# A change to a kernel

A Trainium2 kernel in raw Bass. Each change is traced through the code before it is run; then its result is given, and at the end why.

## The inputs

From the reference program:

~~~python
D_MODEL = 2048
BATCH = 1
SEQ = 256
DEPTH = 2
CHUNK = 64
NORM_EPS = 1e-6
MLSTM_HEADS = 4
MLSTM_DQK = 128
MLSTM_DV = 256
GATE_SOFTCAP = 15.0
RET_HEADS = 4
RET_DK = 256
RET_DV = 256
ROPE_BASE = 10000.0
GDN_QK_HEADS = 16
GDN_V_HEADS = 32
GDN_DK = 128
GDN_DV = 128
CONV_WIDTH = 4
D_FF = -(-8 * D_MODEL // (3 * 256)) * 256
MLSTM_QK_W = MLSTM_HEADS * MLSTM_DQK
MLSTM_V_W = MLSTM_HEADS * MLSTM_DV
RET_QK_W = RET_HEADS * RET_DK
RET_V_W = RET_HEADS * RET_DV
L0_SPLITS = [MLSTM_QK_W, MLSTM_QK_W, MLSTM_V_W, MLSTM_V_W, 2 * MLSTM_HEADS,
             RET_QK_W, RET_QK_W, RET_V_W, RET_V_W]
L0_IN_W = sum(L0_SPLITS)
L0_MIX_W = MLSTM_V_W + RET_V_W
GDN_QK_W = GDN_QK_HEADS * GDN_DK
GDN_V_W = GDN_V_HEADS * GDN_DV
GDN_CONV_C = 2 * GDN_QK_W + GDN_V_W
L1_SPLITS = [GDN_CONV_C, GDN_V_W, GDN_V_HEADS, GDN_V_HEADS]
L1_IN_W = sum(L1_SPLITS)
kernel_name = 'hybrid_mlstm_retention_gdn_trunk'
_drawn_inputs = setup_inputs
def setup_inputs(seed: int = 0) -> dict:
    key = jax.random.key(seed)
    ks = jax.random.split(key, 32)
    f32 = jnp.float32
    def dense(k, fan_in, fan_out):
        return jax.random.normal(k, (fan_in, fan_out), f32) * (fan_in ** -0.5)
    def gain(k, n):
        return 1.0 + 0.02 * jax.random.normal(k, (n,), f32)
    x = jax.random.normal(ks[0], (BATCH, SEQ, D_MODEL), f32)
    positions = jnp.broadcast_to(jnp.arange(SEQ, dtype=jnp.int32)[None, :], (BATCH, SEQ))
    i_bias = 0.1 * jax.random.normal(ks[1], (MLSTM_HEADS,), f32)
    f_bias = jnp.linspace(3.0, 6.0, MLSTM_HEADS, dtype=f32) + 0.1 * jax.random.normal(ks[2], (MLSTM_HEADS,), f32)
    dt = jnp.exp(jax.random.uniform(ks[3], (GDN_V_HEADS,), f32, minval=math.log(1e-3), maxval=math.log(1e-1)))
    return {
        'x': x,
        'positions': positions,
        'l0_norm_mix': gain(ks[4], D_MODEL),
        'l0_w_in': dense(ks[5], D_MODEL, L0_IN_W),
        'l0_gate_bias': jnp.concatenate([i_bias, f_bias]),
        'l0_mlstm_norm': gain(ks[6], MLSTM_V_W),
        'l0_w_out': dense(ks[7], L0_MIX_W, D_MODEL),
        'l0_norm_ffn': gain(ks[8], D_MODEL),
        'l0_w_gate': dense(ks[9], D_MODEL, D_FF),
        'l0_w_up': dense(ks[10], D_MODEL, D_FF),
        'l0_w_down': dense(ks[11], D_FF, D_MODEL),
        'l1_norm_mix': gain(ks[12], D_MODEL),
        'l1_w_in': dense(ks[13], D_MODEL, L1_IN_W),
        'l1_conv_w': jax.random.normal(ks[14], (CONV_WIDTH, GDN_CONV_C), f32) * (CONV_WIDTH ** -0.5),
        'l1_a_log': jnp.log(jax.random.uniform(ks[15], (GDN_V_HEADS,), f32, minval=1.0, maxval=16.0)),
        'l1_dt_bias': dt + jnp.log(-jnp.expm1(-dt)),
        'l1_gdn_norm': gain(ks[16], GDN_DV),
        'l1_w_out': dense(ks[17], GDN_V_W, D_MODEL),
        'l1_norm_ffn': gain(ks[18], D_MODEL),
        'l1_w_gate': dense(ks[19], D_MODEL, D_FF),
        'l1_w_up': dense(ks[20], D_MODEL, D_FF),
        'l1_w_down': dense(ks[21], D_FF, D_MODEL),
        'final_norm': gain(ks[22], D_MODEL),
    }
def setup_inputs(seed=0):
    import zlib
    import numpy as np
    out = dict(_drawn_inputs(seed))
    spreads = {}
    factors = {'l0_mlstm_norm': 6.029,
     'l0_norm_ffn': 3.506,
     'l1_norm_mix': 3.893,
     'l1_gdn_norm': 6.219,
     'l1_norm_ffn': 14.561,
     'final_norm': 8.017}
    for name, (base, spread) in spreads.items():
        noise = np.random.default_rng([zlib.crc32(name.encode()), seed]).standard_normal(out[name].shape)
        drawn = base * np.exp(spread * noise) if base else spread * noise
        out[name] = __import__('jax').numpy.asarray(drawn.astype(out[name].dtype))
    for name, factor in factors.items():
        out[name] = (out[name] * factor).astype(out[name].dtype)
    return out
~~~

## The kernel

This version passes the check below. Parts that the changes do not touch are left out, as marked.

~~~python
from contextlib import ExitStack
import numpy as np
import concourse.bass as bass
from concourse import mybir
F32 = mybir.dt.float32
F32R = mybir.dt.float32r
I32 = mybir.dt.int32
ALU = mybir.AluOpType
ACT = mybir.ActivationFunctionType
AX = mybir.AxisListType
P = 128
SEQ, D = 256, 2048
M = SEQ // P
KT = D // P
# ... lines 15 to 22 left out
CW = 4
ROUNDS = 4
LEAF = 32
HQ, HV = QKH // ROUNDS, VH // ROUNDS
# ... lines 27 to 81 left out
MLSTM_HEAD = ["rows", "d_psum", "d_max", "d_exp", "s_psum", "s_prod", "st_psum", "st_copy", "num_psum", "num_div"]
# ... lines 83 to 97 left out
Z_GATED = [146, 149, 164, 167, 173, 181, 189]
GDN_GATE_STEPS = ["raw", "exp", "log1p", "sums", "sums_exp", "neg"]
# ... lines 100 to 105 stand in the diff
    return lambda r, step: r * len(steps) + at[step]
D_AT = counts(0, 1)
TOK_AT = counts(K, V0, Q, V1)
GRAM_AT = counts("kk", "kq")
ROOT_AT = counts("k", "q")
LEAF_AT = counts("T", "TT")
LEVEL_PSUM = counts("q32_0", "q32_1", "T32_0", "T32_1", "q64_0", "q64_1", "TT64_0", "TT64_1")
LEVEL_COPY = counts("q32_0", "q32_1", "q64_0", "q64_1")
LEVEL_SUB = counts("T32_0", "T32_1", "TT64_0", "TT64_1")
END_PSUM = counts("vn0", "s", "o0", "ks", "qs", "vn1", "o1")
END_ACT = counts("vn0", "s", "qs", "vn1")
END_DVE = counts("o0", "rhs1", "o1")
def build(nc, A, out):
    with ExitStack() as ctx:
        def sb(name, shape, dt=F32):
            return ctx.enter_context(nc.sbuf_tensor(name, shape, dt))
        def sem(name):
            return ctx.enter_context(nc.semaphore(name))
# ... lines 124 to 129 left out
        hT_hi = sb("hT_hi", [P, KT, SEQ], F32R)
        hT_lo = sb("hT_lo", [P, KT, SEQ], F32R)
        const = sb("const", [P, CONST_W])
        gains = sb("gains", [P, 4, KT])
        ssq = sb("ssq", [P, M, 4])
        mean = sb("mean", [P, M])
        rms = sb("rms", [P, M])
        rstd = sb("rstd", [P, M])
        epsc = sb("epsc", [P, 2])
# ... lines 139 to 150 left out
        KB = 1024
# ... lines 152 to 188 left out
        kkm = at(72 * KB, [P, M, HQ, P])
# ... lines 190 to 193 left out
        lead = at(84 * KB, [P, LEAF, LEAF])
        leaf_t = at(88 * KB, [P, LEAF, LEAF // 2])
        diag = at(90 * KB, [P, M * HV, LEAF])
        leaf_T = at(84 * KB, [P, M * HV, LEAF])
        leaf_TT = at(86 * KB, [P, M * HV, LEAF])
        Q32 = at(88 * KB, [P, M, HV, LEAF])
# ... lines 200 to 203 left out
        o_dram = nc.dram_tensor("o_rounds", (SEQ, VH * GD), F32, kind="Internal").ap()
# ... lines 205 to 208 left out
        oT_hi = at(0, [P, 2 * KT, SEQ], F32R)
        oT_lo = at(32 * KB, [P, 2 * KT, SEQ], F32R)
        fgain = nc.alloc_sbuf_tensor_at("fgain", [P, D], F32, offset=hT_at)
# ... lines 212 to 217 stand in the diff
        hi_done = sem("hi_done")
        lo_done = sem("lo_done")
# ... lines 220 to 224 left out
        eps_set = sem("eps_set")
        xs_copied = sem("xs_copied")
# ... lines 227 to 232 stand in the diff
        rstd_done = sem("rstd_done")
# ... lines 234 to 243 left out
        gate_step = sem("gate_step")
        conv_tr = sem("conv_tr")
        conv_tap = sem("conv_tap")
        conv_sum = sem("conv_sum")
        conv_silu = sem("conv_silu")
        tok_tr = sem("tok_tr")
        tok_copy = sem("tok_copy")
        lam_set = sem("lam_set")
        d_psum = sem("d_psum")
        d_exp = sem("d_exp")
        eat_psum = sem("eat_psum")
        et_copy = sem("et_copy")
# ... lines 256 to 268 left out
        lev_sub = sem("lev_sub")
        end_psum = sem("end_psum")
        end_act = sem("end_act")
# ... lines 272 to 277 left out
        o_loaded = [sem(f"o_loaded{r}") for r in range(ROUNDS - 1)]
# ... lines 279 to 289 left out
        def l0_slots(mixer, w):
            if w in L0_SLOTS:
# ... lines 292 to 298 stand in the diff
        flat = lambda t: t.rearrange("p a b -> p (a b)")
        quarter = lambda b: slice(b * LEAF, (b + 1) * LEAF)
# ... lines 301 to 303 left out
        conv_out = (qkT[:, 4:8], vT, qkT[:, 0:4], vT)
        block = ctx.enter_context(nc.Block())
        @block.sync
        def _(sp):
# ... lines 308 to 328 left out
            sp.dma_start(gains[:], A["gains"].rearrange("p (n k) -> p n k", n=4)).then_inc(first_in, 16)
# ... lines 330 to 364 left out
            for b, col in enumerate(l1_cols):
                if b == 1:
# ... lines 367 to 369 left out
                    sp.dma_start(conv_w[:], A["conv"].rearrange("p (c w) -> p c w", w=CW)).then_inc(l1_const, 16)
# ... lines 371 to 390 left out
        def _(pool):
# ... lines 392 to 398 left out
                    nc.gpsimd.tensor_tensor(lam[:, c], C["after"].unsqueeze(1).to_broadcast([P, HV, P]),
                                            of_round(1, r, c).unsqueeze(2).to_broadcast([P, HV, P]), ALU.mult
                                            ).then_inc(lam_set, 1)
            def gdn(r):
                pool.wait_ge(a_set, D_AT(r, 1))
                nc.gpsimd.memset(TT[:], 0.0).then_inc(tt_zero, 1)
                pool.wait_ge(eat_psum, D_AT(r, 1))
# ... lines 406 to 412 left out
                pool.wait_ge(tok_copy, TOK_AT(r, K))
# ... lines 414 to 417 left out
                if r < ROUNDS - 1:
                    pool.wait_ge(lev_psum, LEVEL_PSUM(r, "TT64_1"))
# ... lines 420 to 425 left out
            pool.wait_ge(gate_step, GATE_AT["log1p"])
# ... lines 427 to 434 left out
        def _(pe):
# ... lines 436 to 494 left out
            def residual_phase(name, hi, lo, transposed, tiles=range(64), last_f=None, between=None):
                done = 4 * (NORM_OF[name] - 1)
                def xt(i, b):
                    def f():
                        pe.wait_ge(acc_read[1 - b], i + (BLOCK0[name] // 2 + b))
                        pe.wait_ge(xlo_done, i * 2 + (done + b + 3))
                        transposes(xs_tile, aux[0], 4).then_inc(xt_ready, 1)
# ... lines 502 to 505 left out
                if transposed:
                    pe.wait_ge(xlo_done, done + 4 + 3)
            def last_x_block(name):
                def between(w):
                    if w == 1:
                        pe.wait_ge(acc_read[1], BLOCK0[name] // 2 + 2)
                        transposes(xs_tile, aux[0], 4).then_inc(xt_ready, 1)
                    if w == 5:
                        pe.wait_ge(xlo_done, 4 * (NORM_OF[name] + 1))
# ... lines 515 to 598 left out
            def gdn_gates():
                pe.wait_ge(gate_step, GATE_AT["log1p"])
                la = gate_t[:, 1, :]
                nc.tensor.matmul(aux4[2][:, 0:64], C["upto"], la, start=True, stop=True)
                nc.tensor.matmul(aux4[3][:, 0:64], C["after"], la, start=True, stop=True).then_inc(gate_step, 1)
            def gdn(r, s):
                def conv_transposes(b, to):
                    pe.wait_ge(acc_read[b % 2], (BLOCK0["l1"] + 4 * r + b) // 2 + 1)
                    transposes(lambda m, t: qkv[:, m, b * NB + t * P:b * NB + (t + 1) * P], to, 4).then_inc(conv_tr, 1)
                def token_major(b, to):
                    pe.wait_ge(conv_silu, TOK_AT(r, b))
                    for m in range(M):
                        for t in range(4):
                            mm = nc.tensor.transpose(to[:, m * NB + t * P:m * NB + (t + 1) * P],
                                                     conv_out[b][:, t, tokens(m)], ident)
                    mm.then_inc(tok_tr, 1)
                def decays(c, to):
                    pe.wait_ge(lam_set, D_AT(r, c))
                    for n in range(2):
                        mm = nc.tensor.matmul(to[:, n * NB:(n + 1) * NB], C["upto"], flat(lam[:, c, 4 * n:4 * n + 4, :]),
                                              start=True, stop=True)
                    mm.then_inc(d_psum, 1)
                def decays_turned(c, to):
                    pe.wait_ge(d_exp, D_AT(r, c))
                    for h in range(HV):
                        mm = nc.tensor.transpose(to[:, head(h)], EA[:, c, h, :], ident)
                    mm.then_inc(eat_psum, 1)
# ... lines 626 to 639 left out
                def level_q(c, to):
                    for h in range(HV):
                        for b in (0, 2):
                            mm = nc.tensor.matmul(to[quarter(b), h * LEAF:(h + 1) * LEAF], A_[quarter(b + 1), c, h, quarter(b)],
                                                  TT[quarter(b + 1), c, h, quarter(b + 1)], start=True, stop=True)
                    mm.then_inc(lev_psum, 1)
                def level_t(c, to):
                    for h in range(HV):
                        for b in (0, 2):
                            nc.tensor.matmul(to[quarter(b), 256 + h * LEAF:256 + (h + 1) * LEAF], T[quarter(b), c, h, quarter(b)],
                                             Q32[quarter(b), c, h, :], start=True, stop=True)
                        mm = nc.tensor.matmul(to[quarter(1), h * LEAF:(h + 1) * LEAF], Q32[quarter(0), c, h, :],
# ... lines 652 to 654 left out
                    quarters(to, lambda h: A_[HALF:, c, h, 0:HALF], lambda h: TT[HALF:, c, h, HALF:])
                def last_tt(c, to):
# ... lines 657 to 690 stand in the diff
                halves = [aux[1][:, c * NB:(c + 1) * NB] for c in range(M)]
                if s == 23:
                    pe.wait_ge(et_copy, D_AT(r, 1))
# ... lines 694 to 696 left out
                if s == 24:
                    pe.wait_ge(conv_sum, TOK_AT(r, Q))
                    token_major(Q, aux[0])
# ... lines 700 to 703 left out
                if s == 25:
                    pe.wait_ge(tok_copy, TOK_AT(r, Q))
                    products(0, aux[0])
                if s == 26:
                    pe.wait_ge(gram_mask, GRAM_AT(r, "kq"))
                    conv_transposes(V1, aux[0])
                if s == 27:
                    for c in range(M):
                        pe.wait_ge(lev_sub, LEVEL_SUB(r, f"T32_{c}"))
# ... lines 713 to 717 left out
                if s == 30:
                    pe.wait_ge(conv_sum, TOK_AT(r, V1))
                    token_major(V1, aux[0])
                if s == 32:
                    pe.wait_ge(lev_sub, LEVEL_SUB(r, "TT64_0"))
                    pe.wait_ge(tok_copy, TOK_AT(r, V1))
                    per_head(aux[0], lambda h: TT[:, 0, h, :], lambda h: v_tok[h // 4][:, 0, h % 4, :]).then_inc(end_psum, 1)
                vn = lambda c: lambda h: o_r[:, c, head(h)]
                if s == 33:
                    pe.wait_ge(k_tail_set, r + 1)
                    pe.wait_ge(end_act, END_ACT(r, "vn0"))
# ... lines 729 to 734 stand in the diff
                    per_head(aux[0], lambda h: qkT[:, 4 + h // 2, tokens(1)], lambda h: St[:, h, :]).then_inc(end_psum, 1)
# ... lines 736 to 740 left out
                if s == 36:
                    pe.wait_ge(end_act, END_ACT(r, "vn1"))
                    per_head(aux[1], lambda h: ET[:, 1, h, :], vn(1)).then_inc(end_psum, 1)
            pe.wait_ge(first_in, 16 * 2)
            def first_transposes(n):
                pe.wait_ge(x_in[n], 16)
                if n >= 2:
                    pe.wait_ge(xlo_done, n - 1)
                transposes(lambda m, t: x[:, m, n * NB + t * P:n * NB + (t + 1) * P], first_xt[n], 4).then_inc(xt_ready, 1)
            def first_blocks(w):
                if w in (0, 2):
                    first_transposes(2 + w // 2)
                if w in (1, 3, 5):
                    pe.wait_ge(xlo_done, (w + 3) // 2)
            first_transposes(0)
            first_transposes(1)
            pe.wait_ge(xlo_done, 1)
            body("l0a", 0, 2, hT_hi, hT_lo, [None, None], fresh=(0, 1), between=first_blocks)
            body("l0a", 1, 2, hT_hi, hT_lo, [None, None])
# ... lines 760 to 782 left out
            def between_l1(w):
# ... lines 784 to 791 left out
                if w in O_SLOTS:
                    if w == O_SLOTS[0]:
                        pe.wait_ge(o_normed, ROUNDS)
# ... lines 795 to 805 left out
        def _(act):
            def body(name, i, n_body, hook):
                upb = UPB[name]
                for b in range(n_body):
                    for j in range(upb):
# ... lines 811 to 815 left out
                        nc.scalar.activation(whi[:, s, :], wraw[:, s, :], ACT.Copy).then_inc(hi_done, 1)
                        hook(i, b, j)
            def gate_hi(layer):
                act.wait_ge(gw_in, 16 * (layer + 1))
                nc.scalar.activation(gw_hi[layer][:], gw_raw[layer][:], ACT.Copy).then_inc(gw_hi_done, 1)
            def gates_copy(layer):
                act.wait_ge(gw_used, layer + 1)
                w = GW[layer]
                nc.scalar.activation(gates_T[layer][0:w, :], aux4[2][0:w, 0:SEQ], ACT.Copy).then_inc(gates_out, 1)
# ... lines 825 to 829 left out
            def root(norm):
                act.wait_ge(mean_done, norm + 1)
                nc.scalar.activation(rms[:], mean[:], ACT.Sqrt, bias=epsc[:, 0:1], scale=1.0 / D).then_inc(rms_done, 1)
# ... lines 833 to 838 left out
            def x_hi(norm, n, xt):
                act.wait_ge(xt_ready, n + (4 * norm + 1))
                for t in range(4):
                    a = nc.scalar.activation(hT_hi[:, bass.ds(n * 4 + t, 1), :].rearrange("p a b -> p (a b)"),
                                             xt[:, t * SEQ:(t + 1) * SEQ], ACT.Copy,
                                             scale=gains[:, norm, bass.ds(n * 4 + t, 1)])
                return a
            def x_block(norm, n, src):
# ... lines 847 to 849 left out
                a.then_inc(xhi_done, 1)
# ... lines 851 to 867 left out
            def ffn(name, after, n0):
                def f_hi(i):
                    act.wait_ge(ft_ready, i + n0)
                    nc.scalar.activation(fT_hi[:, bass.ds(i * 4 - 4, 4), :].rearrange("p a b -> p (a b)"), aux[1][:, :], ACT.Copy
# ... lines 872 to 884 left out
                body(name, 0, 2, hook)
# ... lines 886 to 894 stand in the diff
                a.then_inc(l0_step, 1)
# ... lines 896 to 899 left out
            def head_rms(at):
                act.drain()
                return nc.scalar.activation(gate_t[:, 9, 8:16], gate_t[:, 9, at:at + 8], ACT.Sqrt, bias=epsc[:, 0:1], scale=1.0 / 256)
            def l0_mixer():
                l0("pos")
                done(nc.scalar.activation(cs[:].rearrange("p a b c -> p (a b c)"), ang[:].rearrange("p a b c -> p (a b c)"), ACT.Sin))
                for i in range(2 * M):
                    yield
                    l0(f"rot{i}_tr")
                    dst = (qrT, krT)[i // M]
                    m = i % M
                    done(nc.scalar.activation(dst[:, :, m * P:(m + 1) * P], aux[i % 2][:, :].rearrange("p (a b) -> p a b", b=P), ACT.Copy))
# ... lines 912 to 914 left out
                done(nc.scalar.activation(g8, g8, ACT.Tanh, scale=1.0 / SOFTCAP))
                l0("cap")
                done(nc.scalar.activation(gate_t[:, 2, 0:8], gate_t[:, 2, 0:8], ACT.Exp, scale=-1.0))
                yield
                l0("m_tr")
                nc.scalar.activation(qmT[:, :, :].rearrange("p a b -> p (a b)"), aux[0][:, :], ACT.Copy)
                done(nc.scalar.activation(kmT[:, :, :].rearrange("p a b -> p (a b)"), aux[1][:, :], ACT.Copy))
# ... lines 922 to 928 left out
                for h in range(MH):
# ... lines 930 to 940 left out
                    done(nc.scalar.activation(st_sb[:], aux4[0][:, 0:3 * P], ACT.Copy))
# ... lines 942 to 947 left out
                for g in range(4):
# ... lines 949 to 954 left out
                    done(nc.scalar.activation(mixT_hi[:, 4 * g:4 * g + 4, :].rearrange("p a b -> p (a b)"), aux[g % 2][:, :], ACT.Copy))
            def pr_out(name, i, b):
                first = {"l0a": QR, "l0b": QM, "l0c": VR}[name]
                copy_out(name, i * 2 + (b - 1), (b + 1) % 2, lambda m: pr[:, m, bass.ds(i * 2 * NB + (first + (b - 1) * NB), NB)],
                         ACT.Silu if name == "l0c" and b > 6 else ACT.Copy)
            def hook_a(i, b, j):
                first = isinstance(i, int) and i == 0
# ... lines 962 to 968 stand in the diff
                            a = squares_of(n, lambda m: x[:, m, n * NB:(n + 1) * NB])
# ... lines 970 to 999 left out
            def gdn_gates():
                act.wait_ge(l1_const, 16 * 4)
                act.wait_ge(gate_step, GATE_AT["raw"])
                nc.scalar.activation(gate_t[:, 2, :], gate_t[:, 2, :], ACT.Exp, scale=-1.0)
                nc.scalar.activation(gate_t[:, 8, 0:32], gate_t[:, 8, 0:32], ACT.Exp)
                nc.scalar.activation(gate_t[:, 0, :], gate_t[:, 0, :], ACT.Sigmoid).then_inc(gate_step, 1)
                yield
                act.wait_ge(gate_step, GATE_AT["sums"])
                nc.scalar.activation(gate_t[:, 4, :], aux4[2][:, 0:64], ACT.Exp)
                nc.scalar.activation(gate_t[:, 5, :], aux4[3][:, 0:64], ACT.Exp).then_inc(gate_step, 1)
            def gdn(r, s):
                def tap(b):
# ... lines 1012 to 1018 stand in the diff
                    act.wait_ge(conv_sum, TOK_AT(r, b))
                    nc.scalar.activation(flat(conv_out[b]), flat(conv_out[b]), ACT.Silu).then_inc(conv_silu, 1)
                def squares(b, to):
                    for i in range(M * HQ):
                        a = nc.scalar.activation(aux[0][:, head(i)], aux[0][:, head(i)], ACT.Square, accum_out=small(2, to + i, 1))
                    a.then_inc(tok_copy, 1)
                    act.drain()
                def exps(c):
                    act.wait_ge(d_psum, D_AT(r, c))
                    nc.scalar.activation(EA[:, c].rearrange("p h n -> p (h n)"), aux[1][:, :], ACT.Exp).then_inc(d_exp, 1)
                def turned(c):
                    act.wait_ge(eat_psum, D_AT(r, c))
                    nc.scalar.activation(ET[:, c].rearrange("p h n -> p (h n)"), aux[1][:, :], ACT.Copy).then_inc(et_copy, 1)
                def value_rows(b):
                    act.wait_ge(tok_tr, TOK_AT(r, b))
                    for c in range(M):
                        for h in range(4):
                            n = HV * c + 4 * (b == V1) + h
                            a = nc.scalar.activation(v_tok[int(b == V1)][:, c, h, :], aux[0][:, c * NB + h * P:c * NB + (h + 1) * P], ACT.Copy,
                                                     scale=small(3, n, 1))
                    a.then_inc(tok_copy, 1)
                def level_copy(step, dst, rows, cols):
                    for c in range(M):
# ... lines 1042 to 1066 stand in the diff
                    for b in range(4):
                        a = nc.scalar.activation(diag[quarter(b), :, :],
                                                 A_[quarter(b), :, :, quarter(b)].rearrange("p c h j -> p (c h) j"), ACT.Copy)
                    a.then_inc(diag_set, 1)
# ... lines 1071 to 1123 stand in the diff
                    act.wait_ge(end_dve, END_DVE(r, "o1"))
                    for c in range(M):
                        for h in range(HV):
                            a = nc.scalar.activation(flat(k_tok[:])[:, head(h)], o_r[:, c, head(h)], ACT.Square,
# ... lines 1128 to 1134 stand in the diff
                act.dma_start(o_z[r][:], o_dram[:, r * HV * GD:(r + 1) * HV * GD].rearrange("(m p) n -> p m n", p=P)
                              ).then_inc(o_loaded[r], 16)
            def qkv_out(b):
                r, q = divmod(b, 4)
                if r:
                    act.wait_ge(conv_tr, TOK_AT(r - 1, q))
# ... lines 1141 to 1146 left out
            def o_split(n):
                act.wait_ge(o_tr, 2 * n + 2)
                for g in range(2):
                    t = O_AT[O_ORDER[n]] * HV + 4 * g
                    nc.scalar.activation(oT_hi[:, t:t + 4, :].rearrange("p a b -> p (a b)"), aux[g][:, :], ACT.Copy, scale=gnorm[:, 0:1]
# ... lines 1152 to 1188 left out
        def _(dve):
            V = nc.vector
            def body(name, i, n_body, hook):
                upb = UPB[name]
                for b in range(n_body):
                    for j in range(upb):
# ... lines 1195 to 1199 left out
                        V.tensor_tensor(wlo[:, s, :], wraw[:, s, :], whi[:, s, :].bitcast(F32), ALU.subtract).then_inc(lo_done, 1)
# ... lines 1201 to 1205 left out
            def recip(norm):
                dve.wait_ge(rms_done, norm + 1)
                V.reciprocal(rstd[:], rms[:]).then_inc(rstd_done, 1)
                dve.drain()
            def x_lo(norm, n):
                dve.wait_ge(xhi_done, n + (4 * norm + 1))
                xt = aux[0] if norm else first_xt[n]
                if norm < 4:
                    for t in range(4):
                        a = V.scalar_tensor_tensor(
                            hT_lo[:, bass.ds(n * 4 + t, 1), :].rearrange("p a b -> p (a b)"),
                            xt[:, t * SEQ:(t + 1) * SEQ], gains[:, norm, bass.ds(n * 4 + t, 1)],
                            hT_hi[:, bass.ds(n * 4 + t, 1), :].rearrange("p a b -> p (a b)").bitcast(F32),
                            op0=ALU.mult, op1=ALU.subtract)
                    a.then_inc(xlo_done, 1)
            def mean_square():
                V.tensor_reduce(mean[:], ssq[:], AX.X, ALU.add).then_inc(mean_done, 1)
            def residual_phase(name, first_block=lambda j: None):
                norm = NORM_OF[name]
                def add(n, parity):
# ... lines 1226 to 1228 left out
                    dve.wait_ge(xhi_done, n + 4 * norm)
# ... lines 1230 to 1299 left out
            def log1p(dst, y, w):
# ... lines 1301 to 1316 left out
                V.tensor_scalar(dst, p, 2.0, None, ALU.mult)
                dve.drain()
# ... lines 1319 to 1325 stand in the diff
            def l0(name):
# ... lines 1327 to 1350 left out
                V.tensor_scalar(d_rows[:, 0, :], C["after"], lf[0], None, ALU.mult)
                V.tensor_scalar(d_rows[:, 1, :], C["ones"], lf[1], None, ALU.mult)
                V.tensor_scalar(d_rows[:, 2, :], C["after"], lf[1], None, ALU.mult)
# ... lines 1354 to 1499 left out
            def gdn_gates():
# ... lines 1501 to 1509 left out
                V.scalar_tensor_tensor(gate_t[:, 2, :], a_pre, -1.0, a_pre, op0=ALU.mult, op1=ALU.max).then_inc(gate_step, 1)
                yield
                dve.wait_ge(gate_step, GATE_AT["exp"])
# ... lines 1513 to 1518 left out
                a.then_inc(gate_step, 1)
                yield
                dve.wait_ge(gate_step, GATE_AT["sums_exp"])
                V.scalar_tensor_tensor(gate_t[:, 7, :], gate_t[:, 0, :], -1.0, gate_t[:, 4, :], op0=ALU.mult, op1=ALU.mult
                                       ).then_inc(gate_step, 1)
                dve.drain()
            def gdn(r, s):
# ... lines 1526 to 1529 left out
                def conv(b):
                    dve.wait_ge(conv_tap, TOK_AT(r, b))
                    dst = conv_out[b]
# ... lines 1533 to 1539 stand in the diff
                            dve.drain()
                    a.then_inc(conv_sum, 1)
                def masked(step, src, half, to):
                    dve.wait_ge(gram, GRAM_AT(r, step))
                    V.tensor_tensor(to[:].rearrange("p c k n -> p (c k) n"), src[:, :].rearrange("p (k n) -> p k n", n=P),
                                    C["low_up"][:, half * P:(half + 1) * P].unsqueeze(1).to_broadcast([P, M * HQ, P]), ALU.mult
                                    ).then_inc(gram_mask, 1)
                def system(c):
                    dve.wait_ge(d_exp, D_AT(r, c))
                    for h in range(HV):
                        a = V.scalar_tensor_tensor(A_[:, c, h, :], EA[:, c, h, :], small(3, 16 + HV * c + h, 1), kkm[:, c, h // 2, :],
                                                   op0=ALU.mult, op1=ALU.mult)
                    a.then_inc(a_set, 1)
                def leaf_start():
                    dve.wait_ge(diag_set, r + 1)
                    V.transpose(lead[:].rearrange("p j i -> p (j i)"),
                                diag[:].rearrange("p k j -> p j k").unsqueeze(2).to_broadcast([P, LEAF, 2, LEAF // 2]))
                    V.tensor_copy(leaf_t[:].rearrange("p i c -> p (i c)"), C["leaf_eye"])
                    dve.drain()
                def leaf(first, last):
                    for j in range(first, last):
                        rows, cols = LEAF - 1 - j, j // 2 + 1
                        p = leaf_p[:, 0:rows * cols].rearrange("p (i c) -> p i c", c=cols)
                        below = leaf_t[:, j + 1:, 0:cols]
                        V.tensor_tensor(p, lead[:, j, j + 1:].unsqueeze(2).to_broadcast([P, rows, cols]),
                                        leaf_t[:, j:j + 1, 0:cols].to_broadcast([P, rows, cols]), ALU.mult)
                        dve.drain()
                        V.tensor_tensor(below, below, p, ALU.subtract)
                        dve.drain()
# ... lines 1569 to 1574 left out
                def level_new(c):
                    dve.wait_ge(lev_psum, LEVEL_PSUM(r, f"T32_{c}"))
                    src = aux[1][:, c * NB:(c + 1) * NB].rearrange("p (e h n) -> p e h n", e=2, n=LEAF)
# ... lines 1578 to 1587 stand in the diff
                    V.tensor_tensor(by_kv(3, 0), per_round(0), by_k(2, 16), ALU.mult)
                    V.tensor_tensor(by_kv(3, 32), per_round(7), by_k(2, 16), ALU.mult)
                    dve.drain()
# ... lines 1591 to 1607 stand in the diff
                if s == 24:
                    for c in range(M):
# ... lines 1610 to 1623 stand in the diff
                        dve.wait_ge(lev_psum, LEVEL_PSUM(r, f"TT64_{c}"))
# ... lines 1625 to 1634 stand in the diff
                                                   op0=ALU.mult, op1=ALU.add)
                    a.then_inc(end_dve, 1)
# ... lines 1637 to 1643 left out
                    V.tensor_tensor(small(2, 48, 8), small(2, 40, 8), small(2, 40, 8), ALU.mult)
                    dve.drain()
# ... lines 1646 to 1652 stand in the diff
                    V.tensor_tensor(by_kv(6, 48), by_kv(6, 32), by_k(2, 40), ALU.mult)
                    dve.drain()
# ... lines 1655 to 1664 left out
            def o_split(n):
                for g in range(2):
                    t = O_AT[O_ORDER[n]] * HV + 4 * g
                    dve.wait_ge(o_hi, 2 * n + g + 1)
                    V.scalar_tensor_tensor(flat2(oT_lo[:, t:t + 4, :]), aux[g][:, :], gnorm[:, 0:1],
                                           flat2(oT_hi[:, t:t + 4, :]).bitcast(F32), op0=ALU.mult, op1=ALU.subtract).then_inc(o_lo, 1)
# ... lines 1671 to 1704 left out
def layout(inputs):
    arrays = {f"in_{name}": np.ascontiguousarray(inputs[name]) for name in WEIGHTS}
    gains = [np.asarray(inputs[n]).reshape(KT, P).T for n in ("l0_norm_mix", "l0_norm_ffn", "l1_norm_mix", "l1_norm_ffn")]
    arrays["in_gains"] = np.ascontiguousarray(np.concatenate(gains, 1))
    conv = np.asarray(inputs["l1_conv_w"]).reshape(CW, -1, P)
# ... lines 1710 to 1724 left out
~~~

## The check

Each version is built for the chip and then run in the instruction-level simulator with its race detector on. The run must end, and the outputs must be finite and agree with the reference within bounds. A version can fail by a data race, a semaphore race, a deadlock, NaN or inf, wrong values, a read of memory that it has not written, or a refusal by the build. The simulator fills memory that was never written with NaN and refuses most reads of bytes that still belong to an earlier tile.

## Change 1, to the kernel above

~~~diff
--- before.py
+++ after.py
@@ -100,6 +100,7 @@
 GATE_AT = {s: i + 1 for i, s in enumerate(GDN_GATE_STEPS)}
 ROUND_AT = [20, 57, 94, 131]
 ROUND_SLOTS = 43
+DECAYS_AT = lambda r, c: (-2, 0)[c] if r == 0 else (-6, -5)[c]
 K, V0, Q, V1 = range(4)
 def counts(*steps):
     at = {s: i + 1 for i, s in enumerate(steps)}
@@ -212,6 +213,7 @@
         assert arena_end <= nc.sbuf_usable_end, (arena_end, nc.sbuf_usable_end)
         acc = [ctx.enter_context(nc.psum_tensor(f"acc{i}", [P, M, NB], F32)) for i in range(2)]
         aux = [ctx.enter_context(nc.psum_tensor(f"aux{i}", [P, 2 * NB], F32)) for i in range(2)]
+        conv_psum = (aux[0], aux[1], aux[0], aux[0])
         first_xt = [aux[0], acc[1][:].rearrange("p m n -> p (m n)")] * 2
         aux4 = [aux[i // 2][:, (i % 2) * NB:(i % 2 + 1) * NB] for i in range(4)]
         raw_in = [sem(f"raw_in{i}") for i in range(SLOTS)]
@@ -227,6 +229,7 @@
         xt_ready = sem("xt_ready")
         xhi_done = sem("xhi_done")
         first_sq = sem("first_sq")
+        first_hi = sem("first_hi")
         xlo_done = sem("xlo_done")
         mean_done = sem("mean_done")
         rms_done = sem("rms_done")
@@ -292,7 +295,7 @@
                 next(mixer)
         def rounds(gdn, u):
             for r in range(ROUNDS):
-                if 0 <= u - ROUND_AT[r] < ROUND_SLOTS:
+                if DECAYS_AT(r, 0) <= u - ROUND_AT[r] < ROUND_SLOTS:
                     gdn(r, u - ROUND_AT[r])
         tokens = lambda c: slice(c * P, (c + 1) * P)
         head = lambda h: slice(h * P, (h + 1) * P)
@@ -657,34 +660,37 @@
                     quarters(to, lambda h: T[0:HALF, c, h, 0:HALF], lambda h: Q64[0:HALF, c, h, :])
                 def level_tt(c, to):
                     per_head(to, lambda h: T[:, c, h, :], lambda h: Q1[:, c, h, :]).then_inc(lev_psum, 1)
+                if s == DECAYS_AT(r, 0):
+                    if r:
+                        pe.wait_ge(lev_sub, LEVEL_SUB(r - 1, "TT64_1"))
+                    else:
+                        pe.wait_ge(gate_step, GATE_AT["sums_exp"])
+                    decays(0, aux[1])
+                if s == DECAYS_AT(r, 1):
+                    pe.wait_ge(d_exp, D_AT(r, 0))
+                    decays(1, aux[1])
+                if s == -1:
+                    if r:
+                        pe.wait_ge(end_act, END_ACT(r - 1, "vn1"))
+                    conv_transposes(K, aux[0])
                 if s == 0:
                     if r:
                         pe.wait_ge(end_dve, END_DVE(r - 1, "o1"))
-                    else:
-                        pe.wait_ge(gate_step, GATE_AT["sums_exp"])
-                    decays(0, aux[1])
-                    if r:
-                        pe.wait_ge(end_act, END_ACT(r - 1, "vn1"))
-                    conv_transposes(K, aux[0])
-                if s == 2:
-                    pe.wait_ge(d_exp, D_AT(r, 0))
-                    decays(1, aux[1])
+                    pe.wait_ge(d_exp, D_AT(r, 1))
+                    conv_transposes(V0, aux[1])
                 if s == 4:
-                    pe.wait_ge(d_exp, D_AT(r, 1))
-                    decays_turned(0, aux[1])
                     pe.wait_ge(conv_sum, TOK_AT(r, K))
                     token_major(K, aux[0])
-                if s == 5:
-                    pe.wait_ge(et_copy, D_AT(r, 0))
+                    pe.wait_ge(conv_sum, TOK_AT(r, V0))
                     products(4, aux[1])
                 if s == 7:
                     pe.wait_ge(gram_mask, GRAM_AT(r, "kk"))
+                    decays_turned(0, aux[1])
+                if s == 8:
+                    pe.wait_ge(tok_copy, TOK_AT(r, K))
+                    token_major(V0, aux[0])
+                    pe.wait_ge(et_copy, D_AT(r, 0))
                     decays_turned(1, aux[1])
-                    pe.wait_ge(tok_copy, TOK_AT(r, K))
-                    conv_transposes(V0, aux[0])
-                if s == 13:
-                    pe.wait_ge(conv_sum, TOK_AT(r, V0))
-                    token_major(V0, aux[0])
                 if s == 15:
                     pe.wait_ge(tok_copy, TOK_AT(r, V0))
                     conv_transposes(Q, aux[0])
@@ -729,6 +735,8 @@
                     per_head(aux[0], lambda h: k_tail[:, h, :], vn(0)).then_inc(end_psum, 1)
                     pe.wait_ge(et_set, r + 1)
                     pe.wait_ge(lev_sub, LEVEL_SUB(r, "TT64_1"))
+                    if r < ROUNDS - 1:
+                        pe.wait_ge(d_exp, D_AT(r + 1, 1))
                     per_head(aux[1], lambda h: ET[:, 0, h, :], vn(0)).then_inc(end_psum, 1)
                 if s == 34:
                     pe.wait_ge(end_act, END_ACT(r, "s"))
@@ -886,9 +894,13 @@
                 with act.Fori(1, FF // NB) as i:
                     body(name, i, 2, hook)
                 return lambda j: f_hi(FF // NB) if j == 7 else None
+            act.wait_ge(eps_set, 1)
+            nc.scalar.activation(rms[:, 0:1], epsc[:, 0:1], ACT.Copy)
             act.wait_ge(first_in, 16 * 2)
-            act.wait_ge(eps_set, 1)
-            x_hi(0, 0, first_xt[0]).then_inc(xhi_done, 1)
+            act.wait_ge(xt_ready, 1)
+            for t in range(4):
+                nc.scalar.activation(hT_hi[:, t, :], first_xt[0][:, t * SEQ:(t + 1) * SEQ], ACT.Copy, scale=gains[:, 0, t:t + 1]
+                                     ).then_inc(first_hi, 1)
             def l0(name):
                 act.wait_ge(l0_step, L0_AT[name])
             def done(a):
@@ -962,7 +974,7 @@
                 if first and b == 0:
                     if j in (1, 3, 5):
                         n = (j + 1) // 2
-                        x_hi(0, n, first_xt[n]).then_inc(xhi_done, 1)
+                        x_hi(0, n, first_xt[n]).then_inc(xhi_done, 2 if n == 1 else 1)
                     if j >= 6:
                         for n in (2 * j - 12, 2 * j - 11):
                             act.drain()
@@ -1012,7 +1024,7 @@
                     act.wait_ge(conv_tr, TOK_AT(r, b))
                     for t in range(4):
                         w = conv_tile(r, b) + t
-                        a = nc.scalar.activation(conv_out[b][:, t, :], aux[0][:, t * SEQ:(t + 1) * SEQ], ACT.Copy,
+                        a = nc.scalar.activation(conv_out[b][:, t, :], conv_psum[b][:, t * SEQ:(t + 1) * SEQ], ACT.Copy,
                                                  scale=conv_w[:, w, CW - 1:CW])
                     a.then_inc(conv_tap, 1)
                 def silu(b):
@@ -1042,25 +1054,27 @@
                         act.wait_ge(lev_psum, LEVEL_PSUM(r, f"{step}_{c}"))
                         nc.scalar.activation(dst[0:rows, c].rearrange("p h n -> p (h n)"), aux[1][0:rows, c * NB:c * NB + cols], ACT.Copy
                                              ).then_inc(lev_copy, 1)
+                for c in range(M):
+                    if s == DECAYS_AT(r, c) + 1:
+                        exps(c)
                 if s == 0:
-                    exps(0)
                     tap(K)
                 if s == 2:
-                    exps(1)
-                if s == 3:
+                    tap(V0)
                     silu(K)
-                if s == 4:
-                    turned(0)
+                if s == 5:
                     act.wait_ge(tok_tr, TOK_AT(r, K))
                     nc.scalar.activation(flat(k_tok[:]), aux[0][:, :], ACT.Copy)
                     act.drain()
                     squares(K, 0)
-                if s == 5:
+                if s == 6:
                     nc.scalar.activation(small(2, 8, 8), small(2, 0, 8), ACT.Sqrt, bias=epsc[:, 0:1], scale=1.0).then_inc(root_set, 1)
                 if s == 7:
+                    silu(V0)
+                if s == 8:
+                    turned(0)
+                if s == 10:
                     turned(1)
-                    tap(V0)
-                if s == 9:
                     act.wait_ge(a_set, D_AT(r, 1))
                     if r:
                         act.wait_ge(o_stored, 16 * r)
@@ -1071,53 +1085,51 @@
                     if r == ROUNDS - 1:
                         act.wait_ge(conv_tr, TOK_AT(r, V0))
                         load_o(0)
-                if s == 11:
-                    silu(V0)
                 if s == 13:
                     value_rows(V0)
-                if s == 15:
+                if s == 17:
                     tap(Q)
-                if s == 21:
+                if s == 22:
                     act.wait_ge(leaf_set, LEAF_AT(r, "TT"))
                     act.wait_ge(tt_zero, r + 1)
                     for b in range(4):
                         a = nc.scalar.activation(TT[quarter(b), :, :, quarter(b)].rearrange("p c h j -> p (c h) j"),
                                                  leaf_TT[quarter(b), :, :], ACT.Copy)
                     a.then_inc(tt_in, 1)
-                if s == 23:
+                if s == 24:
                     level_copy("q32", Q32, 3 * LEAF, HV * LEAF)
                     silu(Q)
-                if s == 24:
+                if s == 25:
                     act.wait_ge(tok_tr, TOK_AT(r, Q))
                     squares(Q, 24)
+                if s == 26:
                     nc.scalar.activation(small(2, 32, 8), small(2, 24, 8), ACT.Sqrt, bias=epsc[:, 1:2], scale=float(GD)).then_inc(root_set, 1)
-                if s == 26:
+                if s == 27:
                     tap(V1)
                 if s == 27 and r == ROUNDS - 1:
                     load_o(1)
                     load_o(2)
-                if s == 27:
+                if s == 28:
                     act.wait_ge(t_in, r + 1)
                     level_copy("q64", Q64, HALF, HV * HALF)
-                if s == 29:
+                if s == 30:
                     silu(V1)
-                if s == 30:
+                if s == 32:
                     act.wait_ge(et_set, r + 1)
                     value_rows(V1)
-                if s == 32:
+                if s == 33:
                     act.wait_ge(end_psum, END_PSUM(r, "vn0"))
                     nc.scalar.activation(o_r[:, 0, :], aux[0][:, :], ACT.Copy).then_inc(end_act, 1)
-                if s == 33:
+                if s == 34:
                     if not r:
                         act.wait_ge(xs_copied, 8)
                     act.wait_ge(end_psum, END_PSUM(r, "s"))
                     nc.scalar.activation(flat(St), aux[0][:, :], ACT.Copy).then_inc(end_act, 1)
-                if s == 34:
+                if s == 36:
                     act.wait_ge(end_psum, END_PSUM(r, "qs"))
                     for h in range(HV):
                         a = nc.scalar.activation(qs[:, h, :], aux[1][:, head(h)], ACT.Copy, scale=of_round(4, r, 1)[:, h:h + 1])
                     a.then_inc(end_act, 1)
-                if s == 35:
                     act.wait_ge(end_psum, END_PSUM(r, "vn1"))
                     nc.scalar.activation(o_r[:, 1, :], aux[0][:, :], ACT.Copy).then_inc(end_act, 1)
                 if s == 38:
@@ -1128,7 +1140,7 @@
                                                      accum_out=small(6, HV * c + h, 1))
                         act.drain()
                     a.then_inc(o_sq, 1)
-                if s == 40:
+                if s == 41:
                     act.wait_ge(o_mean, r + 1)
                     nc.scalar.activation(small(6, 16, 16), small(6, 16, 16), ACT.Sqrt, bias=epsc[:, 0:1], scale=1.0 / GD).then_inc(o_root, 1)
             def load_o(r):
@@ -1319,7 +1331,11 @@
             V.memset(epsc[:, 0:1], EPS)
             V.memset(epsc[:, 1:2], GD * EPS).then_inc(eps_set, 1)
             dve.wait_ge(first_in, 16 * 2)
-            x_lo(0, 0)
+            for t in range(4):
+                dve.wait_ge(first_hi, t + 1)
+                a = V.scalar_tensor_tensor(hT_lo[:, t, :], first_xt[0][:, t * SEQ:(t + 1) * SEQ], gains[:, 0, t:t + 1],
+                                           hT_hi[:, t, :].bitcast(F32), op0=ALU.mult, op1=ALU.subtract)
+            a.then_inc(xlo_done, 1)
             nothing = lambda i, b, j: None
             flat2 = lambda t: t.rearrange("p a b -> p (a b)")
             col = lambda k, a, b: gate_t[:, k, a:b]
@@ -1533,7 +1549,7 @@
                     for lag in range(1, CW):
                         for t in range(4):
                             w = conv_tile(r, b) + t
-                            a = V.scalar_tensor_tensor(dst[:, t, lag:], aux[0][:, t * SEQ:(t + 1) * SEQ - lag],
+                            a = V.scalar_tensor_tensor(dst[:, t, lag:], conv_psum[b][:, t * SEQ:(t + 1) * SEQ - lag],
                                                        conv_w[:, w, CW - 1 - lag:CW - lag], dst[:, t, lag:],
                                                        op0=ALU.mult, op1=ALU.add)
                         if lag < CW - 1:
@@ -1578,10 +1594,13 @@
                     V.tensor_scalar(TT[quarter(0), c, :, quarter(1)], src[quarter(0), 1], -1.0, None, ALU.mult)
                     V.tensor_scalar(TT[quarter(2), c, :, quarter(3)], src[quarter(2), 1], -1.0, None, ALU.mult)
                     V.tensor_scalar(T[quarter(1), c, :, quarter(0)], src[quarter(1), 0], -1.0, None, ALU.mult).then_inc(lev_sub, 1)
-                if s == 1:
+                if s == 0:
                     conv(K)
+                if s == 2:
+                    conv(V0)
+                if s == 5:
+                    masked("kk", aux[1], 0, kkm)
                 if s == 6:
-                    masked("kk", aux[1], 0, kkm)
                     dve.wait_ge(root_set, ROOT_AT(r, "k"))
                     V.reciprocal(small(2, 16, 8), small(2, 8, 8))
                     dve.drain()
@@ -1591,17 +1610,14 @@
                     V.tensor_tensor(by_kv(3, 16), by_kv(3, 0), by_k(2, 16), ALU.mult)
                     V.tensor_tensor(by_kv(3, 32), by_kv(3, 32), by_k(2, 16), ALU.mult)
                     dve.drain()
+                    system(0)
                 if s == 7:
-                    system(0)
-                if s == 8:
                     system(1)
-                if s == 9:
-                    conv(V0)
                 if s == 10:
                     leaf_start()
-                if 10 <= s <= 20:
-                    leaf(max(0, 3 * (s - 10) - 1), 3 * (s - 10) + 2 if s < 20 else LEAF - 1)
-                if s == 20:
+                if 10 <= s <= 19:
+                    leaf(3 * (s - 10), 3 * (s - 10) + 3 if s < 19 else LEAF - 1)
+                if s == 19:
                     leaf_end()
                 if s == 21:
                     conv(Q)
@@ -1610,14 +1626,13 @@
                         level_new(c)
                 if s == 25:
                     masked("kq", aux[0], 1, kqm)
-                if s == 26:
                     dve.wait_ge(gram_mask, GRAM_AT(r, "kq"))
                     for c in range(M):
                         dve.wait_ge(et_copy, D_AT(r, c))
                         e = ET[:, c].rearrange("p (k e) n -> p k e n", e=2)
                         a = V.tensor_tensor(e, e, kqm[:, c].unsqueeze(2).to_broadcast([P, HQ, 2, P]), ALU.mult)
                     a.then_inc(et_set, 1)
-                if s == 27:
+                if s == 26:
                     conv(V1)
                 if s == 28:
                     for c in range(M):
@@ -1625,10 +1640,10 @@
                         changed = TT[0:HALF, c, :, HALF:]
                         V.tensor_tensor(changed, changed, quarter_of(aux[1][0:HALF, c * NB:(c + 1) * NB]), ALU.subtract
                                         ).then_inc(lev_sub, 1)
-                if s == 33:
+                if s == 34:
                     dve.wait_ge(end_psum, END_PSUM(r, "o0"))
                     V.tensor_copy(o_r[:, 0, :], aux[1][:, :]).then_inc(end_dve, 1)
-                if s == 34:
+                if s == 35:
                     dve.wait_ge(end_psum, END_PSUM(r, "ks"))
                     for h in range(HV):
                         a = V.scalar_tensor_tensor(rhs1[:, h, :], aux[0][:, head(h)], small(3, 32 + HV + h, 1), v_tok[h // 4][:, 1, h % 4, :],
@@ -1646,7 +1661,7 @@
                 if s == 39:
                     dve.wait_ge(o_sq, r + 1)
                     V.tensor_tensor(by_kv(6, 16), by_kv(6, 0), by_k(2, 48), ALU.mult).then_inc(o_mean, 1)
-                if s == 41:
+                if s == 42:
                     dve.wait_ge(o_root, r + 1)
                     V.reciprocal(small(6, 32, 16), small(6, 16, 16))
                     dve.drain()
~~~

### Trace

1. The diff, hunk by hunk.
 - `DECAYS_AT` puts the decays of round 0 at s = -2 and 0, and of later rounds at -6 and -5.
 - `conv_psum` moves the V0 convolution to aux[1].
 - `first_hi` is a new semaphore.
 - `rounds` opens each round at its negative s.
 - PE: decays, K and V0 transposes, products and turned decays are moved. A `d_exp` wait is added before o0.
 - ACT prologue: a Copy into `rms`, then four single increments of `first_hi`. `xhi_done` rises by 2 at n = 1.
 - ACT rounds: exps, taps, silus, copies and end steps shift slots.
 - DVE prologue: four waits on `first_hi`.
 - DVE rounds: conv, masked, system, leaf and end steps shift.

2. Slots. Rounds start at 20, 57, 94 and 131, which is 37 apart, so round r at s = -6, -5, -1, 0 is round r-1 at s = 31, 32, 36, 37. The last step used is s = 42, below 43. The loop takes the older round first in each slot.

3. Can the early decays overwrite aux[1] while it is in use? At slot 31, PE waits `lev_sub` for TT64_1 of the older round, so DVE has finished the last level read. ACT runs exps(0) at slot 32. PE waits `d_exp` D_AT(r,0) before decays(1) at slot 32. ACT runs exps(1) at slot 33 after the older round's vn0 copy. PE's o0 waits `d_exp` D_AT(r+1, 1). Every aux[1] handover is ordered. EA's address is left out, so its aliases cannot be checked.

4. Is there a cycle at slots 32 and 33? ACT 32 does value_rows(V1), needing PE 30 and DVE 25, then exps(0), needing PE 31. PE 32 needs that value_rows and then `d_exp`. ACT 33 needs vn0 from PE 32. PE 33 needs ACT 33. Each arrow goes back to work already issued, so no cycle appears.

5. Round 0. At slot 18 PE waits sums_exp and writes aux[1]. The slot in which the gate sums are issued is left out. At slot 19 come K's transposes, and ACT runs exps(0). At slot 20 PE issues decays(1) and then waits `d_exp` D_AT(0,1), which ACT gives in slot 21. ACT's slot 20 needs only K's `conv_tr` from PE 19. ACT must therefore run ahead of PE, which a ring of enough weight slots allows; the value of SLOTS is left out.

6. V0 through aux[1]. V0's transposes at s = 0 wait the older o1 and `d_exp` for c = 1. ACT taps aux[1] at s = 2, and DVE's conv waits `conv_tap`. At s = 4 PE waits `conv_sum` for K and V0 before writing aux[0] and aux[1]. At s = 5 DVE masks kk. At s = 7 PE waits `gram_mask`, then turns c = 0. At s = 8 it waits `tok_copy` K and `et_copy` c = 0. The aux[0] and aux[1] uses are all bracketed.

7. The shared `vT`. tap(V0) of round r at s = 2 follows ACT's value_rows(V1) of r-1, which waited `tok_tr`. tap(V1) at 27 follows value_rows(V0) at 13. Count order stays K, V0, Q, V1 on `conv_tr`, `conv_tap`, `conv_sum`, `tok_tr` and `tok_copy`.

8. DVE conv(V1) is now at s = 26 and ACT's tap at 27. DVE waits for ACT one slot ahead. ACT 27 needs PE 26, which needs DVE's `gram_mask` from 25. No printed ACT wait between needs DVE beyond that point.

9. The leaf runs 3 columns a slot: s = 10 gives 0 to 2, s = 14 gives 12 to 14, s = 18 gives 24 to 26, s = 19 gives 27 to 30. All 31 steps are made, and `leaf_end` follows. value_rows(V0) reads small(3), published through ACT's `a_set` wait at s = 10. system(0) follows the printed drain in s = 6, so kkm from s = 5 is settled.

10. End steps. ACT order stays vn0, s, qs, vn1 (33, 34, 36, 36). PE's s = 36 waits vn1 from ACT 36, whose inputs come from PE 34 and 35 and DVE 35. The counts match `END_ACT` and `END_DVE`.

11. Prologue counts. `xhi_done` is 0 until n = 1 makes it 2. x_lo(0,1) waits 2, n = 2 waits 3, n = 3 waits 4, and later norms see the old totals. The Trainium skill speaks of compute semaphores rising by 1, so an increment of 2 is a lesser doubt. The warm-up Copy reads epsc after `eps_set`; `rms` is rewritten later by ACT itself.

12. Do ACT and DVE share a PSUM bank in the split prologue? `first_xt[0]` is aux[0], 1024 fp32, two banks of 512. SEQ is 256, so t = 0 and 1 lie in the first bank and t = 2 and 3 in the second. Before, `xhi_done` rose only after t = 3, so DVE read when ACT had finished. Now ACT's t = 0 raises `first_hi` to 1 and ACT goes straight on to t = 1, reading columns 256 to 511. DVE passes `dve.wait_ge(first_hi, t + 1)` at 1 and reads columns 0 to 255 of the same bank on all 128 partitions. Nothing orders these two reads.

13. The same holds for t = 2 and 3: DVE at t = 2 meets ACT at t = 3 in the second bank. The Trainium skill's PSUM page states that ScalarE and VectorE reading one bank and quadrant together raise PSUM_COLLISION, reads against reads included, even at disjoint columns, and that readers mostly get wrong data. By contrast `o_split` hands over per whole aux tile, and the level steps per 512-column half, so those stay bank-separate.

14. Weighing. The slot moves close on printed waits, apart from addresses and gate slots that are left out. The prologue's bank sharing is unordered and comes first in the run. It touches no common bytes in conflict, so a detector that looks only at overlapping writes would let it through, which leaves real room for a pass. The forecast is a PSUM bank conflict in the first split; the increment of 2 and unseen aliases rank behind it.

Verdict before the run: it fails with a data race (chance of passing: 46 in 100).

### Result

The version failed with a data race.

~~~text
PsumBankConflict: PSUM bank conflict (core 0): DVE READ(aux0) and the earlier Activation READ(aux0) both use PSUM bank 4, partitions 0-31, and nothing orders them: the earlier instruction is Activation instruction #3 and engine DVE is only synchronized with Activation instructions through #2.
Prior Instruction I-13596 : ACT Activation out=[dt.float32r@hT_hi_set+256:[[4096, 128], [1, 256]]] in=[dt.float32@aux0_set+256:[[1024, 128], [1, 256]], 0, dt.float32@gains_set+1:[[64, 128], [1, 1]], 0] func=ActivationFunctionType.Copy  update:S[first_hi]++1
Current Instruction I-16678 : DVE TensorScalarPtr wait:S[first_hi]>=1 out=[dt.float32r@hT_lo_set:[[4096, 128], [1, 256]]] in=[dt.float32@aux0_set:[[1024, 128], [1, 256]], dt.float32@gains_set:[[64, 128], [1, 1]], dt.float32@hT_hi_set:[[4096, 128], [1, 256]]] op0=AluOpType.mult reverse0=False op1=AluOpType.subtract reverse1=False apply_transpose=False is_tensor_scalar_addr=False is_scalar_tensor_tensor=True is_tensor_tensor_scan=False negate_second_output=False 
~~~

## Trying a fix

Steps 12 and 13 found it: DVE's read of aux0 waits `first_hi` at 1, past Activation #2 (t = 0), while Activation #3 (t = 1, `aux0_set+256`) still uses bank 4. The wait must cover both tiles of a bank, in both banks.

~~~diff
--- before.py
+++ after.py
@@ -1333,5 +1333,5 @@
             dve.wait_ge(first_in, 16 * 2)
             for t in range(4):
-                dve.wait_ge(first_hi, t + 1)
+                dve.wait_ge(first_hi, t // 2 * 2 + 2)
                 a = V.scalar_tensor_tensor(hT_lo[:, t, :], first_xt[0][:, t * SEQ:(t + 1) * SEQ], gains[:, 0, t:t + 1],
                                            hT_hi[:, t, :].bitcast(F32), op0=ALU.mult, op1=ALU.subtract)
~~~

The waits become 2, 2, 4, 4, so DVE enters each bank only after ACT's two reads of it, while ACT may be in the other bank. To reach 4, ACT needs of DVE only `eps_set`, which DVE raises before its `first_hi` waits, so no cycle arises, and the split stays. `first_hi` still ends at 4. The risk is a second fault hidden behind this early one: the moved round slots rest on left-out addresses, ring depth and gate slots, and `xhi_done` rises by 2 once. Chance of passing: 70 in 100.

The patched version passed the check.

The run confirms that waits of 2, 2, 4 and 4 close the conflict in both banks, and that no second fault was hidden behind it in the check; the patched version was not run on a chip. The patch cures the fault and keeps the split, the moved rounds and the warm-up. It gives up only DVE's work in a bank during ACT's second read of that bank. ACT's increments are another place to mend.

## Why change 1 failed

The deciding rule, from the Trainium skill's PSUM page, is that two engines may not use one bank and quadrant at the same time, even where both only read and the bytes differ. Before the change, `xhi_done` rose once, after t = 3, so DVE began only when ACT had left both banks.

A chip is at risk too: the page reports that ScalarE and VectorE reads overlapping in one bank and quadrant raise PSUM_COLLISION, mostly with wrong data.

The trace in hindsight. The forecast was right. Step 12 decided it and step 13 gave the rule. Step 14's "a detector that looks only at overlapping writes would let it through" describes a detector unlike the one run: this one reports read against read, as the message shows.

Steps 3 and 5 rested partly on left-out lines (EA's address, the gate slots, SLOTS). The patched version leaves the `xhi_done` increment of 2 from step 11 in place, and it passed, so that doubt is settled for the check. The same pass covers the moved rounds of steps 3 to 10 in the simulator.

To carry over. When a handover between two engines on a PSUM tile is split into finer pieces, compare the piece with the 512-fp32 bank and the 32-partition quadrant: a count per 256 columns on the same partitions can leave both engines in one bank and quadrant at once, which is a conflict even if both only read.
